# A change to a kernel

A Trainium2 kernel in Tile. Each change is traced through the code before it is run; then its result is given, and at the end why.

## The inputs

From the reference program:

~~~python
D_MODEL = 1024
BATCH = 1
SEQ = 1024
DEPTH = 1
EPS = 1e-6
POOL_WINDOWS = (2, 4, 8, 16)
N_POOL_GROUPS = len(POOL_WINDOWS)
POOL_WIDTH = D_MODEL // 2
POOL_GC = POOL_WIDTH // N_POOL_GROUPS
HEAD_DIM = 64
N_Q_HEADS = (D_MODEL // 2) // HEAD_DIM
N_KV_HEADS = 2
GROUP = N_Q_HEADS // N_KV_HEADS
ATTN_WIDTH = N_Q_HEADS * HEAD_DIM
KV_WIDTH = N_KV_HEADS * HEAD_DIM
WINDOW = 128
BLOCK = 128
NEG_INF = -1e30
ROPE_THETA = 500000.0
ROT_DIM = HEAD_DIM // 4
N_BRANCHES = 2
GATE_WIDTH = N_BRANCHES * D_MODEL
IN_SPLITS = (POOL_WIDTH, POOL_WIDTH + ATTN_WIDTH, POOL_WIDTH + ATTN_WIDTH + KV_WIDTH,
             POOL_WIDTH + ATTN_WIDTH + 2 * KV_WIDTH)
IN_WIDTH = POOL_WIDTH + ATTN_WIDTH + 2 * KV_WIDTH + GATE_WIDTH
D_FF = 4 * D_MODEL
kernel_name = "hybrid_pool_swa_sink_gated_block"
_drawn_inputs = setup_inputs
def setup_inputs(seed: int = 0) -> dict:
    key = jax.random.key(seed)
    ks = jax.random.split(key, 16)
    nrm = jax.random.normal
    f32 = jnp.float32
    def gain(k):
        return 1.0 + 0.1 * nrm(k, (DEPTH, D_MODEL), f32)
    return {
        "x": nrm(ks[0], (BATCH, SEQ, D_MODEL), f32),
        "g_mix_pre": gain(ks[1]),
        "w_in": nrm(ks[2], (DEPTH, D_MODEL, IN_WIDTH), f32) * D_MODEL ** -0.5,
        "b_in": 0.02 * nrm(ks[3], (DEPTH, IN_WIDTH), f32),
        "w_pool": nrm(ks[4], (DEPTH, N_POOL_GROUPS, POOL_GC, POOL_GC), f32) * POOL_GC ** -0.5,
        "pool_scale": 1.0 + 0.1 * nrm(ks[5], (DEPTH, POOL_WIDTH), f32),
        "attn_sinks": 0.5 * nrm(ks[6], (DEPTH, N_Q_HEADS), f32),
        "w_branch_pool": nrm(ks[7], (DEPTH, POOL_WIDTH, D_MODEL), f32) * POOL_WIDTH ** -0.5,
        "w_branch_attn": nrm(ks[8], (DEPTH, ATTN_WIDTH, D_MODEL), f32) * ATTN_WIDTH ** -0.5,
        "w_out": nrm(ks[9], (DEPTH, D_MODEL, D_MODEL), f32) * D_MODEL ** -0.5,
        "g_mix_post": gain(ks[10]),
        "g_mlp_pre": gain(ks[11]),
        "w_up": nrm(ks[12], (DEPTH, D_MODEL, D_FF), f32) * D_MODEL ** -0.5,
        "w_down": nrm(ks[13], (DEPTH, D_FF, D_MODEL), f32) * D_FF ** -0.5,
        "g_mlp_post": gain(ks[14]),
    }
def setup_inputs(seed=0):
    import zlib
    import numpy as np
    out = dict(_drawn_inputs(seed))
    spreads = {}
    factors = {'b_in': 3.3, 'attn_sinks': 8.0}
    for name, (base, spread) in spreads.items():
        noise = np.random.default_rng([zlib.crc32(name.encode()), seed]).standard_normal(out[name].shape)
        drawn = base * np.exp(spread * noise) if base else spread * noise
        out[name] = __import__('jax').numpy.asarray(drawn.astype(out[name].dtype))
    for name, factor in factors.items():
        out[name] = (out[name] * factor).astype(out[name].dtype)
    return out
~~~

## The kernel

This version passes the check below. Parts that the changes do not touch are left out, as marked.

~~~python
import numpy as np
from contextlib import ExitStack, nullcontext
import concourse.bass as bass
import concourse.tile as tile
from concourse import mybir
from concourse._compat import with_exitstack
F32 = mybir.dt.float32
F32R = mybir.dt.float32r
AF = mybir.ActivationFunctionType
ALU = mybir.AluOpType
AX = mybir.AxisListType
P = 128
S = 1024
D = 1024
NT = S // P
NK = D // P
# ... lines 17 to 19 left out
NH = 8
HD = 64
ROT = 16
THETA = 500000.0
F = 4096
NF = F // P
HEAD_ORDER = (0, 4, 1, 5, 2, 6, 3, 7)
# ... lines 27 to 44 stand in the diff
    cp = ctx.enter_context(tc.tile_pool(name="cp", bufs=1))
    bcp = ctx.enter_context(tc.tile_pool(name="bcp", bufs=2))
    st = ctx.enter_context(tc.tile_pool(name="st", bufs=3))
    wp = ctx.enter_context(tc.tile_pool(name="wp", bufs=6))
    sp = ctx.enter_context(tc.tile_pool(name="sp", bufs=3))
    psa_pool = tc.tile_pool(name="psa", bufs=1, space=bass.MemoryType.PSUM)
    psum = {"pool": psa_pool.__enter__(), "bufs": {"sc": 2, "mm": 4}}
    z_dram, y_dram, u_dram, s_dram = (spill[i:j] for i, j in ((0, 16), (16, 20), (20, 24), (24, 28)))
    cnt = [0]
    def nm(s):
        cnt[0] += 1
        return f"{s}_{cnt[0]}"
    def stage(shape):
        return st.tile([P] + shape, F32, tag="st", name=nm("st"))
    def wslot(shape):
        return wp.tile([P] + shape, F32R, tag="wh", name=nm("wh"))
    yp_pool = tc.tile_pool(name="yy", bufs=4, side="right")
    yy = yp_pool.__enter__()
    ga_ = ctx.enter_context(tc.tile_pool(name="ga", bufs=6))
    ap_pool = tc.tile_pool(name="ap", bufs=1)
    ap_ = ap_pool.__enter__()
    def at(tag, bufs, shape, dt=F32):
        return ap_.tile([P] + shape, dt, tag=tag, name=nm(tag), bufs=bufs)
    def bank(tag, shape=None):
        return psum["pool"].tile([P] + (shape or [512]), F32, tag=tag, name=nm(tag), bufs=psum["bufs"][tag])
    def small(n=8, tag="sm"):
        return sp.tile([P, n], F32, tag=tag, name=nm(tag))
    def flat(t):
        return t.rearrange("p a b -> p (a b)")
    def f32(ap):
        return ap.bitcast(F32)
    def split(hi, lo, src, eng=dve, first=None):
        if first is None:
            act.copy(hi, src)
        else:
            first.tensor_copy(hi, src)
        return eng.tensor_tensor(lo, src, f32(hi), ALU.subtract)
    def rsqrt(out_r, sums, n):
        s = small()
        act.activation(s[:, :n], sums, AF.Sqrt, scale=1.0 / D, bias=eps)
        ms = small()
        dve.tensor_scalar(ms[:, :n], sums, 1.0 / D, EPS, ALU.mult, ALU.add)
        r = small()
        dve.reciprocal(r[:, :n], s[:, :n])
        t = small()
        if n == 1:
            dve.scalar_tensor_tensor(t[:, :1], r[:, :1], r[:, :1], ms[:, :1], ALU.mult, ALU.mult)
        else:
            dve.tensor_tensor(t[:, :n], r[:, :n], r[:, :n], ALU.mult)
            dve.tensor_tensor(t[:, :n], t[:, :n], ms[:, :n], ALU.mult)
        dve.tensor_scalar(t[:, :n], t[:, :n], -0.5, 1.5, ALU.mult, ALU.add)
        dve.tensor_tensor(out_r, r[:, :n], t[:, :n], ALU.mult)
# ... lines 97 to 116 left out
    cst = cp.tile([P, C_N], F32, name="cst")
    vec = cp.tile([P, V_N], F32, name="vec")
    snk = cp.tile([P, NH], F32, name="snk")
    nsnk = cp.tile([P, NH], F32, name="nsnk")
    r1 = cp.tile([P, NT], F32, name="r1")
    eps = cp.tile([P, 1], F32, name="eps")
    zeros = nc.const_aps.tensor(0.0, [P, 512], F32).bitcast(F32R)
    ws_first = stage([768])
    nc.scalar.dma_start(ws_first[:, :512], w_qkv[0][:, :512])
    dve.memset(eps, EPS)
    pad = sp.tile([P, 32], F32, name="pad", bufs=1)
    dve.memset(pad, NEG)
    warm = small(1, "warm")
    act.activation(warm, eps, AF.Identity)
    ident = cst[:, C_ID:C_ID + P]
    from_prev = cst[:, C_MASK:C_MASK + P].bitcast(mybir.dt.uint32)
    own_t = cst[:, C_MASK + P:C_MASK + 2 * P]
    neg = pad[:, :1]
    def bcast(src, n):
        t = bcp.tile([P, 1024], F32, tag="bc", name=nm("bc"))
        nc.sync.dma_start(t[:, :n], src.unsqueeze(0).broadcast_to([P, n]))
        return t
    xpool = tc.tile_pool(name="xp", bufs=16, side="right", reuse_waits="tile")
# ... lines 140 to 223 stand in the diff
        a, b = pre[h] = stage([2, 2, 256]), stage([2, 2, 256])
        for t, c in ((a, 0), (b, 2)):
            for i in range(2):
                nc.sync.dma_start(t[:, i].rearrange("p m (k n) -> p m k n", n=P),
                                  w_ba[4 * h + i:4 * h + i + 3:2, :, c:c + 2, :].rearrange("m p k n -> p m k n"))
    def presum(h):
        (a11, a21), (a12, a22) = ([flat(t[:, i]) for i in range(2)] for t in pre[h])
# ... lines 231 to 239 left out
    def presum_store(h):
        a, b = pre.pop(h)
        for j, t in enumerate((b[:, 1], a[:, 0], b[:, 0], a[:, 1])):
            nc.sync.dma_start(s_dram[2 * h:2 * h + 2, :, 256 * j:256 * j + 256].rearrange("m p c -> p m c"), t)
    presum_load(0)
    khi = at("khi", 1, [S], F32R)
# ... lines 246 to 298 stand in the diff
    def wide(ap):
        return ap.unsqueeze(1).unsqueeze(1).broadcast_to([P, 2, 2, P])
    def score_all(n):
        for g in range(2):
            score(n, g)
    def score(n, g):
        qt = qts[n]
        k0 = max(n - 1, 0) * P
        nk = 2 * P if n else P
        if g == 0:
            scores[n] = at("s8", 3, [2, 4, P])
        s4 = scores[n][:, :, 2 * g:2 * g + 2, :]
        sb = bank("sc", [2, 2, 256])
        for i in range(2):
            m = 2 * g + i
            for j, (qx, kx) in enumerate(((0, klo), (1, khi), (0, khi))):
                for kv in range(2):
                    r = slice(kv * HD, (kv + 1) * HD)
                    pe.matmul(sb[:, kv, i, :nk], qt[r, qx, m * P:(m + 1) * P], kx[r, k0:k0 + nk],
                              start=j == 0, stop=j == 2)
        act.copy(s4, sb[:, :, :, nk - P:nk])
        prev[n, g] = s4, sb[:, :, :, :P] if n else wide(neg)
    prev, soft = {}, {}
    def score_prev(n, g):
        s4, other = prev.pop((n, g))
        dve.copy_predicated(s4, wide(from_prev), other)
    def softmax_max(n):
        s8 = scores[n].rearrange("p a b k -> p (a b) k")
# ... lines 327 to 331 left out
    def softmax_exp(n, heads):
        s8, nmx, es, den = soft[n]
# ... lines 334 to 337 left out
    def softmax_scale(n):
        s8, nmx, es, den = soft.pop(n)
# ... lines 340 to 343 left out
    def attend_t(n):
        s8 = scores.pop(n)
        pt = [at("s4", 4, [NH, P], F32R) for _ in range(2)]
        bs = bank("sc", [2, 4, P])
        for kv in range(2):
# ... lines 349 to 352 left out
    def attend_own(n):
        if n:
            pt = probs[n][0]
            pc = [at("s4", 4, [NH, P], F32R) for _ in range(2)]
            for t, s in zip(pc, pt):
                dve.tensor_tensor(t, f32(s), own_t.unsqueeze(1).broadcast_to([P, NH, P]), ALU.mult)
            probs[n] = pt, pc
    WINDOW = ((HD, 0), (3 * HD, 4 * HD))
    def attend_v(n):
        pt, pc = probs.pop(n)
        yt = yy.tile([P, 2, 512], F32, tag="y", name=nm("yt"))
        vp = ((vs[n - 1], pt), (dvs[n], pc)) if n else ((vs[0], pt),)
        yb = bank("sc", [2, 512])
        mms = [(kv, v, p, ph) for v, p in vp for ph in range(2) for kv in range(2)]
        for j, (kv, v, p, ph) in enumerate(mms):
            c = WINDOW[kv][ph]
            pe.matmul(yb[:, kv], v[:, c:c + P], p[ph][:, 4 * kv:4 * kv + 4].rearrange("p i q -> p (i q)"),
                      start=j < 2, stop=j >= len(mms) - 2)
        act.copy(flat(yt), flat(yb))
        for kv in range(2):
            attend_store(nc.sync, n, yt, kv, kv)
        halves[n] = yt
    halves = {}
    def attend_store(q, n, yt, kv, h, **how):
        q.dma_start(y_dram[:, kv * HD:(kv + 1) * HD, n * P:(n + 1) * P].rearrange("m p q -> p m q"),
                    yt[h * HD:(h + 1) * HD, kv, :].rearrange("p (m q) -> p m q", q=P), **how)
    def attend_sum(n):
# ... lines 380 to 390 stand in the diff
        hi, lo = wslot(shape), wslot(shape)
        split(hi, lo, ws)
        return hi, lo
    def mm_fm(bs, whi, wlo, rhs, nk):
        for k in range(nk):
            for th in range(2):
                for hl in range(2):
                    pe.matmul(bs[th], whi[:, k, :], rhs(k, hl, th), start=k == 0 and hl == 0, stop=False)
            for th in range(2):
                pe.matmul(bs[th], wlo[:, k, :], rhs(k, 0, th), start=False, stop=k == nk - 1)
    def xr(k, hl, th):
        return xs_[k][th][:, hl, :]
    OPERAND = {1: "B11", 2: "B21", 3: "B22", 4: "T4", 5: "T1", 6: "T2", 7: "T3"}
    class Pairs:
        def __init__(self, src, big, result, close_first, close0, close1, close_third):
            self.src, self.big, self.result = src, big, result
# ... lines 407 to 411 left out
        def load(self, f, t=None):
            t = stage([NK, P]) if t is None else t
            nc.sync.dma_start(t, self.src[f])
            self.raw[f] = t
        def operand(self, p, i):
            r0, r1_ = self.raw[2 * p], self.raw.get(2 * p + 1)
            if i in (5, 6, 3):
                if p not in self.sums:
                    self.sums[p] = ga_.tile([P, 2, 4, P], F32, tag="ga", name=nm("ws"))
                    dve.tensor_tensor(self.sums[p][:, 0], r1_[:, :4], r1_[:, 4:], ALU.add)
                src, s2 = self.sums[p][:, 0], self.sums[p][:, 1]
                if i == 6:
                    dve.tensor_tensor(s2, src, r0[:, :4], ALU.subtract)
                    src = s2
                elif i == 3:
                    src = r0[:, 4:]
                    dve.tensor_tensor(src, src, s2, ALU.subtract)
            elif i == 7:
                src = r0[:, :4]
                dve.tensor_tensor(src, r0[:, :4], r1_[:, :4], ALU.subtract)
            else:
                src = r0[:, :4] if i == 1 else r0[:, 4:] if i == 2 else r1_[:, 4:]
# ... lines 434 to 436 left out
        def both(self, p, i, j, src, tile_):
            hi, lo = tile_([2, 4, P]), tile_([2, 4, P])
# ... lines 439 to 442 left out
            t = self.sums[p] = ga_.tile([P, 2, 4, P], F32, tag="ga", name=nm("ws"))
# ... lines 444 to 457 left out
        def mm(self, b, p, i, kts=range(4), after=False):
# ... lines 459 to 472 left out
        def start(self, p, b, src=None):
# ... lines 474 to 534 left out
    def ar(shape):
        return ga_.tile([P] + shape, F32R, tag="ga", name=nm("ar"))
    def half(p, i):
        if i == 1:
            gt.f0[p] = ga_.tile([P, S], F32, tag="ga", name=nm("f0"))
# ... lines 540 to 549 left out
        act.copy(f[:, 512:] if i == 1 else f[:, :512], b)
        if i == 2:
            nc.sync.dma_start(f_spill(p), gt.f0.pop(p))
    def load_wb(gi):
        ws = stage([D])
        nc.sync.dma_start(ws, w_bp[gi])
        sc = vec[:, V_PS + gi:V_PS + gi + 1]
        def high():
            wb[gi] = wslot([D]), wslot([D])
            act.activation(wb[gi][0], ws, AF.Identity, scale=sc)
        def low():
            dve.scalar_tensor_tensor(wb[gi][1], ws, sc, f32(wb[gi][0]), ALU.mult, ALU.subtract)
        (lazy if gi > 1 else between[0]).extend((high, low))
    def wb_mm(gi):
        whi, wlo = wb[gi]
        t = ga_.tile([P, D], F32, tag="ga", name=nm("wt"))
        bs = [bank("mm") for _ in range(2)]
        for dj, b in enumerate(bs):
            if dj:
                yield 3 * 0.227
            for j, (ph, w) in enumerate(((0, whi), (1, whi), (0, wlo))):
                pe.matmul(b, wpts[0][:, ph, gi, :], w[:, dj * 512:(dj + 1) * 512], start=j == 0, stop=j == 2)
        for dj, b in enumerate(bs):
            act.copy(t[:, dj * 512:(dj + 1) * 512], b)
        nc.sync.dma_start(wbp_dram[:, :, gi, :].rearrange("m c n -> c m n"), t.rearrange("c (m n) -> c m n", n=P))
        yield 3 * 0.227
    wpts = []
    spilled = (8, 9, 0, 1, 2, 3, 4, 5)
# ... lines 578 to 603 stand in the diff
            if j == 0:
                between[0].append(lambda: gt.operand(*steps[1]))
                between[0].append(lambda: gt.operand(*steps[2]))
            between[0].append(lambda j=j: gt.operand(*steps[j + 3]))
            if i == 1:
                gt.load(2 * steps[j + 4][0])
# ... lines 610 to 612 left out
            yield from half(p, i)
            if j % 4 == 3:
                flush(lazy)
                yield from wb_mm(gi)
    stream = others()
    owed = [0.0]
    def fill(t):
        owed[0] += t
        while owed[0] > 0:
            c = next(stream, None)
            if c is None:
                owed[0] = 0.0
                return
            owed[0] -= c
    chains = {}
    def chain_start(gi):
        f = chains[gi][0]
        act.activation(f, f, AF.Identity, bias=vec[:, V_BU + gi:V_BU + gi + 1])
        chains[gi] = f, 1
    def chain_steps(gis):
        for gi in gis:
            f, step = chains[gi]
            w = WINDOWS[gi]
            if gi % 2 == 0:
                t = g32([S])
# ... lines 638 to 644 stand in the diff
            dve.tensor_copy(t[:, :step], f[:, :step])
            if step == 1:
                chain_u.append((gi, f))
            chains[gi] = t, 2 * step
    chain_u = []
    def chain_neg():
        if chain_u:
            gi, f = chain_u.pop(0)
            act.activation(f, f, AF.Identity, scale=-1.0 * WINDOWS[gi])
            nc.scalar.dma_start(u_dram[gi], f)
    pool_raw = {}
    def pool_diff(gi):
        w, (t, step) = WINDOWS[gi], chains.pop(gi)
        dve.scalar_tensor_tensor(t[:, :w - 1], t[:, :w - 1], 1.0 * w, cst[:, C_CNT:C_CNT + w - 1], ALU.mult, ALU.mult)
        nc.gpsimd.dma_start(t, u_dram[gi], accum_op=ALU.add)
        pool_raw[gi] = t
    def pool_split(gi, tile_):
        hi, lo = ysp[gi] = [flat(tile_([2, 512])) for _ in range(2)]
        t, r = pool_raw.pop(gi), 1.0 / WINDOWS[gi]
        act.activation(hi, t, AF.Identity, scale=r)
        dve.scalar_tensor_tensor(lo, t, r, f32(hi), ALU.mult, ALU.subtract)
    def gate_first(f, b):
        act.copy(f, b)
    def gate_close(m, f):
        gate_finish(m, f)
    def gate_finish(m, f):
        dve.tensor_tensor(f, f, rb, ALU.mult)
# ... lines 672 to 676 left out
        act.activation(f, f, AF.Sigmoid, bias=vec[:, V_BG + m:V_BG + m + 1])
# ... lines 678 to 682 left out
    def gate_result():
        return flat(yy.tile([P, 2, 512], F32, tag="y", name=nm("z")))
# ... lines 685 to 687 left out
    def load_x(kt, place):
        for k in (kt, 4 + kt):
            t = place()
            nc.sync.dma_start(t, xt[k])
            raw_x.setdefault(kt, []).append(t)
    def scale_gate(kt):
        a = raw_x[kt][0]
        act.activation(a, a, AF.Identity, scale=vec[:, V_G + kt:V_G + kt + 1])
    def sum_gate(kt):
        gb = vec[:, V_G + 4 + kt:V_G + 5 + kt]
        a0, a1, b0, b1 = (t[:, th * 512:(th + 1) * 512] for t in raw_x[kt] for th in range(2))
# ... lines 699 to 702 left out
    def split_gate(kt, place):
        for names, src in zip((("T1", "T3"), ("T4", "T2")), raw_x.pop(kt)):
            hi, lo = place(), place()
            split(flat(hi), flat(lo), src)
            for i, n in enumerate(names):
                gt.X[n][kt] = hi[:, i, :], lo[:, i, :]
    for kt in range(4):
        for n, (k, th) in (("B11", (kt, 0)), ("B21", (4 + kt, 0)), ("B22", (4 + kt, 1))):
# ... lines 711 to 744 stand in the diff
        softmax_exp(0, range(3, 8))
        score_prev(1, 0)
# ... lines 747 to 753 stand in the diff
        wpts.append(wpt)
        fill(3.7)
        for n in range(NT):
            attend_t(n)
            attend_own(n)
            if n == 0:
                presum(1)
            flush(due[0])
            if n + 1 < NT:
                early = 1.0 if n > 2 else 0.0
                softmax_exp(n + 1, range(4))
                fill(early)
                softmax_exp(n + 1, range(4, 8))
# ... lines 767 to 772 stand in the diff
                hurry[0] = False
            else:
                fill(4.0)
                split_gate(0, lambda: xp.tile([P, 2, 512], F32R, tag="x", name=nm("T")))
            if n == 6:
                scale_gate(0)
# ... lines 779 to 784 left out
            hurry[0] = n < NT - 3
            fill(1.2 if n < NT - 1 else 0.0)
            hurry[0] = False
            if n + 2 < NT:
                score_all(n + 2)
                if n == 0:
                    presum(1)
                score_prev(n + 2, 0)
                score_prev(n + 2, 1)
            if n == 2:
# ... lines 795 to 804 stand in the diff
            if n + 2 < NT:
                softmax_max(n + 2)
            if n:
                attend_sum(n - 1)
        gt.sums56(8)
        gt.sums37(8)
        fill(1e3)
# ... lines 812 to 816 left out
        attend_sum(NT - 1)
    ap_pool.__exit__(None, None, None)
    psa_pool.__exit__(None, None, None)
    psum["pool"] = ctx.enter_context(tc.tile_pool(name="ps", bufs=4, space=bass.MemoryType.PSUM,
                                                reuse_waits="tile"))
    psum["bufs"] = {"at": 4, "mm": 4}
    gp_pool = tc.tile_pool(name="gp", bufs=17, reuse_waits="tile")
# ... lines 824 to 828 left out
    def g_place():
        return g32([S])
    def load_f0(p):
        f = gt.f0[p] = ga_.tile([P, S], F32, tag="ga", name=nm("f0")) if 1 <= p <= 7 else g32([S])
# ... lines 833 to 835 left out
    def xp_tile(shape):
        return xp.tile([P] + shape, F32R, tag="x", name=nm("wx"))
# ... lines 838 to 840 left out
    with tc.manual_schedule(engines={mybir.EngineType.PE, mybir.EngineType.DVE, mybir.EngineType.Activation,
                                     mybir.EngineType.SP}):
        load_x(1, g_place)
        load_x(2, g_place)
        gt.m1(6, bank("mm"), ga_.tile([P, S], F32, tag="ga", name=nm("f0")))
        gt.split37(8, wslot)
        gt.split56(8, wslot)
        gt.m1(7, bank("mm"), ga_.tile([P, S], F32, tag="ga", name=nm("f0")))
# ... lines 849 to 859 left out
        held = g32([2, 512])
# ... lines 861 to 912 left out
    def attn_lo(name, o):
        hi, lo = attn[name]
# ... lines 915 to 922 left out
        act.activation(flat(t), flat(t), AF.Identity, scale=-1.0)
# ... lines 924 to 928 left out
    def yp_tile(shape):
        return xp.tile([P] + shape, F32R, tag="x", name=nm("yp"))
# ... lines 931 to 936 left out
    with tc.manual_schedule(engines=MANUAL):
# ... lines 938 to 942 left out
        gt.mm(gt.chain[0], 0, 6, after=True)
# ... lines 944 to 949 left out
        gt.mm(gt.chain[0], 0, 7, after=True)
# ... lines 951 to 1024 left out
        hi = wslot([NK, P])
        act.copy(flat(hi), flat(ba_sums[p]))
        ba_sums[p] = ba_sums[p], hi
    def ba_sums_lo(p):
        q, hi = ba_sums.pop(p)
        lo = wslot([NK, P])
        dve.tensor_tensor(flat(lo), flat(q), flat(f32(hi)), ALU.subtract)
        ba_put(p, (5, 6, 3, 7), hi, lo)
    def ba_mm(b, p, i, after=False):
# ... lines 1034 to 1044 left out
        ba_mm(b, p, 2, after=True)
        dve.tensor_tensor(z[:, U], z[:, U], b, ALU.mult)
    def ba_m6(p):
        ba_f[p] = ga_.tile([P, S], F32, tag="ga", name=nm("fv"))
# ... lines 1049 to 1061 left out
        ba_mm(b, p, 4, after=True)
# ... lines 1063 to 1065 left out
        ba_mm(b, p, 3, after=True)
        dve.tensor_tensor(f, f, b, ALU.add)
        dve.tensor_tensor(z[:, V], z[:, V], f, ALU.mult)
    with tc.manual_schedule(engines=MANUAL):
# ... lines 1070 to 1080 left out
        gt.mm(c, 6, 4, after=True)
# ... lines 1082 to 1084 left out
        gt.mm(e, 6, 3, after=True)
# ... lines 1086 to 1100 left out
        gt.mm(b7, 7, 4, after=True)
# ... lines 1102 to 1108 left out
        gt.mm(b5, 7, 3, after=True)
# ... lines 1110 to 1161 left out
        act.activation(dst, src, AF.Identity, scale=-1.0)
# ... lines 1163 to 1166 left out
    def merged(m):
        zp = zm[m]
        first, second = zp[:, :512], zp[:, 512:]
        if m < 4:
            if m % 2 == 0:
                s3raw.append(ga_.tile([P, 2, 512], F32, tag="ga", name=nm("s3")))
# ... lines 1173 to 1180 left out
    def sum4(k):
        first = zm[4 + k][:, :512]
# ... lines 1183 to 1185 left out
    def wo_split(name, c, src, tile_):
        hi, lo = tile_(name + "h"), tile_(name + "l")
# ... lines 1188 to 1199 left out
    def wo_early(name):
        return yy.tile([P, D], F32R, tag="y", name=nm(name))
    def wraw(shape):
        return wp.tile([P] + shape, F32, tag="wh", name=nm("qr"))
# ... lines 1204 to 1214 left out
        for th in range(2):
# ... lines 1216 to 1220 left out
    with tc.manual_schedule(engines=MANUAL):
# ... lines 1222 to 1251 left out
    xqpool = tc.tile_pool(name="xq", bufs=4, side="right", reuse_waits="tile")
    xq = xqpool.__enter__()
    opool = tc.tile_pool(name="wo", bufs=12, side="right", reuse_waits="tile")
# ... lines 1255 to 1258 left out
    junk_b = bcp.tile([P, D], F32, tag="bc", name="junk_b")
# ... lines 1260 to 1273 left out
    def wo_mm(bs, a, w, after=False):
# ... lines 1275 to 1330 left out
        tmp = ga_.tile([P, 2, 512], F32, tag="ga", name=nm("tt"))
# ... lines 1332 to 1334 left out
        act.activation(t3, b12, AF.Identity, scale=g1)
# ... lines 1336 to 1344 left out
    def both_splits(n1, n2, kt, src):
        hi, lo = (yy.tile([P, 2, 512], F32R, tag="y", name=nm(n1)) if kt == 0 else
                  fp.tile([P, 2, 512], F32R, tag="T", name=nm(n1)) for _ in range(2))
# ... lines 1348 to 1355 left out
    def up_close0(m, f):
        act.activation(f[:, 512:], f[:, 512:], AF.Relu)
        act.activation(f, f, AF.Square)
        def store():
# ... lines 1360 to 1363 left out
            s4 = (g32([S]) if m < 2 * NF0 else bcp.tile([P, S], F32, tag="bc", name=nm("s4")))
# ... lines 1365 to 1388 left out
            else:
                q.dma_start(fd[:, 0, :], f[:, :512])
                hi, lo = g[:, :512], f[:, 512:]
# ... lines 1392 to 1394 left out
            def last_part():
                hi, lo = s4[:, :512], s4[:, 512:]
# ... lines 1397 to 1425 left out
    with tc.manual_schedule(engines=MANUAL):
# ... lines 1427 to 1443 left out
        def s12(k):
            hi, lo = gr([D]), gr([D])
# ... lines 1446 to 1482 left out
    with tc.manual_schedule(engines={mybir.EngineType.PE}):
# ... lines 1484 to 1536 left out
    fpool = tc.tile_pool(name="fp", bufs=12, side="right", reuse_waits="tile")
# ... lines 1538 to 1552 left out
        up.m1(p, bank("mm"), bcp.tile([P, S], F32, tag="bc", name=nm("f0")) if p < 6 else None)
# ... lines 1554 to 1556 left out
    with tc.manual_schedule(engines={mybir.EngineType.PE}):
# ... lines 1558 to 1616 left out
    up.rest(0, ga_.tile([P, S], F32, tag="ga", name="f1_first"), b6, b7, bank("at"), done=(6, 7),
            b4=bank("mm"))
    for p in range(1, NP):
        first = p < NF0
# ... lines 1621 to 1670 left out
    rpool = tc.tile_pool(name="rp", bufs=16, side="right", reuse_waits="tile")
    rp = rpool.__enter__()
    dl = ctx.enter_context(tc.tile_pool(name="dl", bufs=16, reuse_waits="tile"))
# ... lines 1674 to 1683 left out
    def held(name, dt=F32):
# ... lines 1685 to 1690 left out
    def later(name, s_):
# ... lines 1692 to 1742 left out
        tt = res["T", s_] = (bcp.tile([P, 4, 256], F32, tag="bc", name=nm("T")) if s_ == NS - 1 else
                             dl.tile([P, 4, 256], F32, tag="x", name=nm("T"), bufs=9))
# ... lines 1745 to 1761 left out
    PARTS = {1: (0, 0, 2, 0), 2: (0, 2, 2, 2), 3: (1, 2, 2, 3), 4: (0, 3, 3, 3), 5: (1, 0, 3, 0), 6: (1, 1, 3, 2),
# ... lines 1763 to 1767 left out
    def quarters_mm(i, s_):
# ... lines 1769 to 1778 left out
        for q in order:
            fs, fk, ws, wk = PARTS[q]
            for t in range(2):
                for j, (fh, wh) in enumerate(PASSES):
                    pe.matmul(part[q][:, t, :], o[fs][fh][:, fk, t * P:(t + 1) * P], o[ws][wh][:, wk, :],
                              start=q not in onto and (s_, t, j) == (0, 0, 0), stop=(s_, t, j) == (NS - 1, 1, 2),
                              skip_group_check=q in onto)
# ... lines 1786 to 1802 left out
    def down_mm(i, s_, bs, after, order, last=(NS - 1, 1)):
# ... lines 1804 to 1810 left out
        squared.append(act.activation(junk, v, AF.Square, scale=ROOT_D, accum_out=sq[:, dj, n:n + 1]))
# ... lines 1812 to 1901 left out
        for name, first, n in LOADS:
# ... lines 1903 to 1938 left out
    def down_step(j, i, s_):
# ... lines 1940 to 1975 left out
        for t in range(4):
            if i == 1:
                act.copy(u[t], bs[t])
            elif i == 2:
                act.copy(c11[t], bs[t])
            elif i == 4:
                n = 4 + t
                late = [(s2, k2, t2) for s2, t2 in LATE_ORDER[t] for k2 in range(2)]
                if t == 3:
                    down_mm(i, s_, bs, False, late[:-2], late[-3])
                    with tc.manual_schedule(engines=CORE):
# ... lines 1987 to 1994 left out
    with tc.manual_schedule(engines={mybir.EngineType.DVE}):
        for j in range(1, AHEAD):
            operands(*steps[j])
        for j, step in enumerate(steps[:-1]):
            down_step(j, *step)
    down_step(len(steps) - 1, *steps[-1])
    rpool.__exit__(None, None, None)
def _layout(inputs):
    a = {k: np.asarray(v) for k, v in inputs.items()}
# ... lines 2004 to 2011 stand in the diff
    x = a["x"][0]
    consts = np.zeros((P, C_N), f)
    consts[:, C_ID:C_ID + P] = np.eye(P, dtype=f)
    consts[:, C_MASK:C_MASK + P] = np.triu(np.ones((P, P), f), 1)
# ... lines 2016 to 2023 stand in the diff
        b_in[:512].reshape(4, P).T,
# ... lines 2025 to 2030 stand in the diff
        ("x", x.reshape(NT, P, D)),
# ... lines 2032 to 2042 stand in the diff
        ("w_bp", a["w_branch_pool"][0].reshape(4, P, D)),
        ("w_ba", fm(a["w_branch_attn"][0].reshape(NH, HD, D)[list(HEAD_ORDER)].reshape(512, D), 8)),
        ("w_o", a["w_out"][0].reshape(NK, P, D)),
        ("w_up", fm(a["w_up"][0], NF)),
        ("w_dn", a["w_down"][0].reshape(NF, P, D)),
    ]
def kernel(**inputs):
# ... lines 2050 to 2053 left out
    for name, arr in _layout(inputs):
        arrays[f"in_{name}_dram"] = np.ascontiguousarray(arr)
        args.append(nc.dram_tensor(f"in_{name}_dram", arr.shape, F32, kind="ExternalInput").ap())
    x1 = nc.dram_tensor("x1_dram", (NT, P, D), F32, kind="Internal").ap()
    spill = nc.dram_tensor("spill_dram", (28, P, S), F32, kind="Internal").ap()
    wbp = nc.dram_tensor("wbp_dram", (8, P, 4, P), F32, kind="Internal").ap()
    fd = nc.dram_tensor("f_dram", (NF // 2, P, 9, 512), F32, kind="Internal").ap()
    out = nc.dram_tensor("out_0_dram", (NT, P, D), F32, kind="ExternalOutput").ap()
    with tile.TileContext(nc) as tc:
        block_kernel(tc, *args, x1, spill, wbp, fd, out)
    r = run_bass_kernel_spmd(nc, [arrays], core_ids=[0])
    return r.results[0]["out_0_dram"].reshape(1, S, D)
~~~

## The check

Each version is built for the chip and then run in the instruction-level simulator with its race detector on. The run must end, and the outputs must be finite and agree with the reference within bounds. A version can fail by a data race, a semaphore race, a deadlock, NaN or inf, wrong values, a read of memory that it has not written, or a refusal by the build. The simulator fills memory that was never written with NaN and refuses most reads of bytes that still belong to an earlier tile. Tile gives a tile its slot at its first write; tiles of one tag take their slots in the order in which the code first writes them, while other ready work may be reordered; a deadlock over slots is found when the kernel is built.

## Change 1, to the kernel above

~~~diff
--- before.py
+++ after.py
@@ -27,18 +27,17 @@
 PASSES = ((0, 0), (0, 1), (1, 0))
 C_ID = 0
 C_MASK = C_ID + P
-C_COS = C_MASK + 2 * P
-C_SIN = C_COS + NT * 8
-C_CNT = C_SIN + NT * 8
+C_CNT = C_MASK + 2 * P
 C_N = C_CNT + 16
 V_G = 0
 V_BU = V_G + 8
 V_BG = V_BU + 4
 V_PS = V_BG + 16
 V_ONE = V_PS + 4
-V_N = V_ONE + 1
+V_BQ = V_ONE + 1
+V_N = V_BQ + 6
 @with_exitstack
-def block_kernel(ctx: ExitStack, tc, xt, x, consts, vecs, sinks, b_qkv, g_post, g_mlp, g_mlp_post,
+def block_kernel(ctx: ExitStack, tc, xt, x, consts, vecs, sinks, rot, g_post, g_mlp, g_mlp_post,
                  w_qkv, w_u, w_g, w_pool, w_bp, w_ba, w_o, w_up, w_dn, x1_dram, spill, wbp_dram, f_dram, out):
     nc = tc.nc
     act, dve, pool, pe = nc.scalar, nc.vector, nc.gpsimd, nc.tensor
@@ -140,84 +139,90 @@
     xp = xpool.__enter__()
     xs_ = []
     wq, wkv = [], []
-    def mm_q(n, k, bq):
-        for j, (xh, h) in enumerate(PASSES):
-            pe.matmul(bq, xs_[k][n // 4][:, xh, n % 4 * P:(n % 4 + 1) * P], wq[k][:, h, :],
-                      start=k == 0 and j == 0, stop=k == NK - 1 and j == 2)
-    def bkv_of(n):
-        return bkv[n // 2 * 2][:, n % 2, :] if n < 4 else bkv[n][:, 0, :]
-    def mm_kv(n, k, joint=False):
-        for j, (xh, h) in enumerate(PASSES):
-            pe.matmul(bkv_of(n), xs_[k][n // 4][:, xh, n % 4 * P:(n % 4 + 1) * P],
-                      wkv[k // 2][:, h, k % 2, :], start=k == 0 and j == 0 and not (joint and n % 2),
-                      stop=k == NK - 1 and j == 2 and not (joint and n % 2 == 0))
-    bq01, bq23 = bank("sc", [2, 512]), bank("sc", [2, 512])
-    bq = {0: bq01[:, 0, :], 1: bq01[:, 1, :], 2: bq23[:, 0, :], 3: bq23[:, 1, :]}
+    def w_in_of(f, k, h):
+        return wq[k][:, h, f * P:(f + 1) * P] if f < 4 else wkv[k // 2][:, h, k % 2, (f - 4) * P:(f - 3) * P]
+    def mm_in(f, th, k, a=0, b=512):
+        for j, (wh, xh) in enumerate(PASSES):
+            pe.matmul(b_in[f, th][:, a:b], w_in_of(f, k, wh), xs_[k][th][:, xh, a:b],
+                      start=k == 0 and j == 0 and a == 0, stop=k == NK - 1 and j == 2, skip_group_check=b < 512 or a > 0)
+    b_in = {}
+    for f in (0, 2):
+        t = bank("sc", [2, 512])
+        b_in[f, 0], b_in[f + 1, 0] = t[:, 0, :], t[:, 1, :]
     bz = bank("mm")
-    bkv = {0: bank("mm", [2, 256]), 2: bank("mm", [2, 256])}
+    for f in (4, 5):
+        b_in[f, 0] = bank("mm")
     for j in range(9):
         pe.matmul(bz, zeros[:, :P], zeros, start=j == 0, stop=j == 8)
-    def scaled(t, xs, gk, th, a, b):
-        src = xs[:, th * 512 + a:th * 512 + b]
-        act.activation(t[:, 0, a:b], src, AF.Identity, scale=gk)
-        dve.scalar_tensor_tensor(t[:, 1, a:b], src, gk, f32(t[:, 0, a:b]), ALU.mult, ALU.subtract)
-    later = []
+    def scaled(k, th, xs, a=0, b=512):
+        t, gk = xs_[k][th], vec[:, V_G + k:V_G + k + 1]
+        act.activation(t[:, 0, a:b], xs[:, a:b], AF.Identity, scale=gk)
+        dve.scalar_tensor_tensor(t[:, 1, a:b], xs[:, a:b], gk, f32(t[:, 0, a:b]), ALU.mult, ALU.subtract)
     ssq = small()
-    def square_row(n):
-        t = at(*(("qkv", 3) if n % 2 == 0 else ("s4", 4)), [S])
+    def square_row(n, t):
         nc.sync.dma_start(t, x[n])
         act.activation(t, t, AF.Square, accum_out=ssq[:, n:n + 1])
-    for k in range(NK):
-        xs = at("s4", 4, [S])
-        ws = stage([768]) if k else ws_first
-        if k < 2:
+    rb = bcp.tile([P, 1024], F32, tag="bc", name="rb_all")
+    tv = bcp.tile([P, 1024], F32, tag="bc", name="tv")
+    def make_rb(th):
+        c, n = slice(th * 512, (th + 1) * 512), slice(4 * th, 4 * th + 4)
+        rsqrt(r1[:, n], ssq[:, n], 4)
+        row = z_dram[0][0][c]
+        nc.gpsimd.dma_start(row.rearrange("(n p) -> p n", p=P), r1[:, n])
+        nc.gpsimd.dma_start(rb[:, c], row.unsqueeze(0).broadcast_to([P, 512]))
+    with tc.manual_schedule(engines={mybir.EngineType.PE}):
+        for k in range(NK):
+            if k % 2 == 0:
+                xs = at("s4", 4, [S])
+                wkv.append(ga_.tile([P, 2, 2, 256], F32R, tag="ga", name=nm("wkv")))
+            xk = xs[:, k % 2 * 512:(k % 2 + 1) * 512]
+            ws = stage([768]) if k else ws_first
             if k == 0:
                 nc.sync.dma_start(vec, vecs)
-            for a, b in ((0, 256), (256, 512)) if k == 0 else ((0, 512),):
-                nc.sync.dma_start(xs[:, a:b], xt[k][:, a:b])
-            if k:
+                for a, b in ((0, 256), (256, 512)):
+                    nc.sync.dma_start(xk[:, a:b], xt[k][:, a:b])
+                nc.sync.dma_start(ws[:, 512:], w_qkv[k][:, 512:])
+            else:
+                nc.sync.dma_start(xk, xt[k][:, :512])
                 nc.sync.dma_start(ws, w_qkv[k])
+            xs_.append([xp.tile([P, 2, 512], F32R, tag="x", name=nm("x")) for _ in range(2)])
+            q = wslot([2, 512]) if k < 6 else ga_.tile([P, 2, 512], F32R, tag="ga", name=nm("wq"))
+            kv = wkv[-1]
+            wq.append(q)
+            if k == 0:
+                split(q[:, 0, :], q[:, 1, :], ws[:, :512], first=dve)
+                scaled(k, 0, xk, 0, 256)
+                scaled(k, 0, xk, 256, 512)
             else:
-                nc.sync.dma_start(ws[:, 512:], w_qkv[k][:, 512:])
-            later.append((k, xs))
-        else:
-            nc.sync.dma_start(xs, xt[k])
-            nc.sync.dma_start(ws, w_qkv[k])
-            if k == 2:
-                for i, t in later:
-                    nc.sync.dma_start(t[:, 512:], xt[i][:, 512:])
-        halves_ = [xp.tile([P, 2, 512], F32R, tag="x", name=nm("x")) for _ in range(2)]
-        gk = vec[:, V_G + k:V_G + k + 1]
-        q = wslot([2, 512]) if k < 6 else ga_.tile([P, 2, 512], F32R, tag="ga", name=nm("wq"))
-        if k % 2 == 0:
-            wkv.append(ga_.tile([P, 2, 2, 256], F32R, tag="ga", name=nm("wkv")))
-        kv = wkv[-1]
-        first = k == 0
-        if first:
-            split(q[:, 0, :], q[:, 1, :], ws[:, :512], first=dve)
-        for a, b in ((0, 256), (256, 512)) if first else ((0, 512),):
-            scaled(halves_[0], xs, gk, 0, a, b)
-        if not first:
-            split(q[:, 0, :], q[:, 1, :], ws[:, :512])
-        split(kv[:, 0, k % 2, :], kv[:, 1, k % 2, :], ws[:, 512:])
-        if k >= 2:
-            scaled(halves_[1], xs, gk, 1, 0, 512)
-        xs_.append(halves_)
-        wq.append(q)
+                scaled(k, 0, xk)
+                split(q[:, 0, :], q[:, 1, :], ws[:, :512])
+            split(kv[:, 0, k % 2, :], kv[:, 1, k % 2, :], ws[:, 512:])
+            if k == 0:
+                for a in (0, 256):
+                    for f in range(4):
+                        mm_in(f, 0, k, a, a + 256)
+            elif k < 6:
+                for f in range(4):
+                    mm_in(f, 0, k)
+            if k < 6:
+                for f in (4, 5):
+                    mm_in(f, 0, k)
+        for f in (4, 5, 0, 1, 2, 3):
+            for k in (6, 7):
+                mm_in(f, 0, k)
         for n in range(4):
-            mm_q(n, k, bq[n])
-        for n in range(4):
-            mm_kv(n, k, joint=True)
-        if k == 2:
-            for i, t in later:
-                scaled(xs_[i][1], t, vec[:, V_G + i:V_G + i + 1], 1, 0, 512)
-        if k >= 5:
-            square_row(k - 5)
-    for n in range(3, NT):
-        square_row(n)
+            square_row(n, at("qkv", 3, [S]) if n < 3 else at("s4", 4, [S]))
+        make_rb(0)
+        for k in range(NK):
+            if k % 2 == 0:
+                xs = flat(yy.tile([P, 2, 512], F32, tag="y", name=nm("xs")))
+            nc.sync.dma_start(xs[:, k % 2 * 512:(k % 2 + 1) * 512], xt[k][:, 512:])
+            scaled(k, 1, xs[:, k % 2 * 512:(k % 2 + 1) * 512])
+        for n in range(4, NT):
+            square_row(n, at("s8", 3, [2, 4, P]).rearrange("p a b k -> p (a b k)") if n < 7 else at("s4", 4, [S]))
+        make_rb(1)
     nc.sync.dma_start(cst, consts)
     nc.sync.dma_start(snk, sinks.unsqueeze(0).broadcast_to([P, NH]))
-    bq_b = bcast(b_qkv, 768)
     dve.tensor_scalar(nsnk, snk, -1.0, None, ALU.mult)
     pre = {}
     def presum_load(h):
@@ -246,53 +251,64 @@
     klo = at("klo", 1, [S], F32R)
     vs, dvs = {}, {}
     qts = {}
-    tfs = {}
-    def tf_of(n):
-        if n not in tfs:
-            tfs[n] = flat(yy.tile([P, 2, 512], F32, tag="y", name=nm("tf"))) if n in (2, 3, 7) else at("qkv", 3, [1024])
-        return tfs[n]
-    def pre_q(n):
-        dve.scalar_tensor_tensor(tf_of(n)[:, :512], bq[n], r1[:, n:n + 1], bq_b[:, :512], ALU.mult, ALU.add)
-    def pre_kv(n):
-        dve.scalar_tensor_tensor(tf_of(n)[:, 512:768], bkv_of(n), r1[:, n:n + 1], bq_b[:, 512:768], ALU.mult, ALU.add)
-    def rotate(n):
-        tf = tf_of(n)
-        t = tf[:, :768].rearrange("p (h d) -> p h d", d=HD)
-        c = cst[:, C_COS + 8 * n:C_COS + 8 * n + 8].unsqueeze(1).unsqueeze(1).broadcast_to([P, 10, 2, 8])
-        s = cst[:, C_SIN + 8 * n:C_SIN + 8 * n + 8].unsqueeze(1).unsqueeze(1).broadcast_to([P, 10, 2, 8])
-        rot = t[:, :10, :ROT].rearrange("p h (a b) -> p h a b", a=2)
-        a = tf[:, 768:928].rearrange("p (h a b) -> p h a b", a=2, b=8)
-        b = sp.tile([P, 10, 2, 8], F32, tag="rb", name=nm("rb"), bufs=1)
-        eng = pool if n else dve
-        eng.tensor_tensor(a, rot, c, ALU.mult)
-        eng.tensor_tensor(b, rot, s, ALU.mult)
-        eng.tensor_tensor(rot[:, :, 0, :], a[:, :, 0, :], b[:, :, 1, :], ALU.subtract)
-        eng.tensor_tensor(rot[:, :, 1, :], a[:, :, 1, :], b[:, :, 0, :], ALU.add)
-    vfs = {}
+    raw_r, raw_q = {}, {}
+    def raw_in(th):
+        raw_r[th] = at("qkv", 3, [2, 512])
+        raw_q[th] = (yy.tile([P, 2, 512], F32, tag="y", name=nm("q")) if th else at("qkv", 3, [2, 512]),
+                     at("qkv", 3, [2, 512]))
+    def raw_of(f, th):
+        return raw_r[th][:, f - 4, :] if f > 3 else raw_q[th][f // 2][:, f % 2, :]
+    def close_in(f, th):
+        t = raw_of(f, th)
+        dve.tensor_tensor(t, b_in.pop((f, th)), rb[:, th * 512:(th + 1) * 512], ALU.mult)
+        act.activation(t, t, AF.Identity, bias=vec[:, V_BQ + f:V_BQ + f + 1])
+    NR = 80
+    tables, turned, raw_k = {}, {}, {}
+    def load_table(th):
+        tables[th] = at("s4", 4, [2, 512])
+        nc.sync.dma_start(tables[th][:NR], rot[th])
+    def turn(th, eng):
+        t, tab = raw_r[th][:NR], tables.pop(th)
+        turned[th] = [at("s4", 4, [2, 512])[:NR] for _ in range(2)]
+        for i, o in enumerate(turned[th]):
+            eng.tensor_tensor(o, t, tab[:NR, i, :].unsqueeze(1).broadcast_to([NR, 2, 512]), ALU.mult)
+    def turn_end(th, eng):
+        t, (a, b) = raw_r[th][:NR], turned.pop(th)
+        eng.tensor_tensor(t[:, 0], a[:, 0], b[:, 1], ALU.subtract)
+        eng.tensor_tensor(t[:, 1], a[:, 1], b[:, 0], ALU.add)
+    MOVES = ((0, 0, 16, 56), (1, 0, 8, 48), (1, 8, 16, 72))
+    def rows_in(q, th, dst, m):
+        for i, a, b, to in MOVES:
+            q.dma_start(dst[to:to + b - a], raw_r[th][16 * m + a:16 * m + b, i, :])
+    def keys_rest(q, th):
+        t = raw_k[th] = at("s4", 4, [512])
+        q.dma_start(t[:48], raw_r[th][NR:, 0, :])
+        q.dma_start(t[NR:], raw_r[th][NR:, 1, :])
+    def values_out(q, th, m):
+        q.dma_start(tv[32 * m:32 * m + 32, th * 512:(th + 1) * 512], raw_of(m, th)[48:80])
+    def split_k(th):
+        c = slice(th * 512, (th + 1) * 512)
+        split(khi[:, c], klo[:, c], raw_k.pop(th))
     def split_v(src, tag, bufs):
         t = at(tag, bufs, [6, HD], F32R)
         pool.memset(f32(t[:, ::5, :]), 0.0)
         split(t[:, 1::3, :], t[:, 2:4, :], src, pool, pool)
         return flat(t)
-    def post_qkv(n):
-        tf = tfs.pop(n)
-        t = tf[:, :768].rearrange("p (h d) -> p h d", d=HD)
-        bt, bk = bank("mm"), bank("mm")
-        for m in range(4):
-            pe.transpose(bt[:, m * P:(m + 1) * P], tf[:, m * P:(m + 1) * P], ident)
-        pe.transpose(bk[:, :P], tf[:, 512:640], ident)
-        qt = at("qt", 2, [2, 512], F32R)
-        split(qt[:, 0, :], qt[:, 1, :], bt)
-        ks = slice(n * P, (n + 1) * P)
-        split(khi[:, ks], klo[:, ks], bk[:, :P])
-        qts[n] = qt
-        vf = at("vf", 3, [2, HD])
-        pool.tensor_copy(vf, t[:, 10:12, :])
-        vfs[n] = vf
+    def split_q(n):
+        qt = qts[n] = at("qt", 2, [2, 512], F32R)
+        for i, src in enumerate(raw_q[n // 4]):
+            hi, lo = (qt[:, h, i * 256:(i + 1) * 256].rearrange("p (m k) -> p m k", k=P) for h in range(2))
+            split(hi, lo, src[:, :, n % 4 * P:(n % 4 + 1) * P])
+    def post_v(n):
+        b = bank("mm")
+        t = tv[:, n * P:(n + 1) * P]
+        pe.transpose(b[:, :P], t, ident)
+        act.copy(t, b[:, :P])
+        vf, old = (tv[:, i * P:(i + 1) * P].rearrange("p (h d) -> p h d", d=HD) for i in (n, max(n - 1, 0)))
         vs[n] = split_v(vf, "v", 4)
         if n:
             dv = at("df", 1, [2, HD])
-            pool.tensor_tensor(dv, vf, vfs.pop(n - 1), ALU.subtract)
+            pool.tensor_tensor(dv, vf, old, ALU.subtract)
             dvs[n] = split_v(dv, "dv", 3)
     scores = {}
     SCALE = HD ** -0.5
@@ -380,11 +396,6 @@
         yt = halves.pop(n)
         for kv in range(2):
             attend_store(nc.gpsimd, n, yt, kv, 1 - kv, accum_op=ALU.add)
-    rb = bcp.tile([P, 1024], F32, tag="bc", name="rb_all")
-    def make_rb():
-        row = z_dram[0][0]
-        nc.sync.dma_start(row.rearrange("(n p) -> p n", p=P), r1)
-        nc.sync.dma_start(rb, row.unsqueeze(0).broadcast_to([P, S]))
     def load_w(src, shape):
         ws = stage(shape)
         nc.sync.dma_start(ws, src)
@@ -578,26 +589,28 @@
     def f_spill(p):
         return u_dram[2 * p - 16] if p > 7 else z_dram[2 * p]
     def others():
-        for n in range(4, NT):
-            bq[n] = bank("mm")
+        raw_in(1)
+        for f in (4, 5, 0, 1, 2, 3):
+            b_in[f, 1] = bank("mm")
             for k in range(NK):
-                mm_q(n, k, bq[n])
-                if n == NT - 1 and k == 3:
+                mm_in(f, 1, k)
+                if f == 3 and k == 3:
                     flush(between[0])
                     flush(between[1])
                 if k == NK - 1:
-                    pre_q(n)
+                    close_in(f, 1)
+                    if f == 5:
+                        keys_rest(nc.sync, 1)
+                        turn(1, pool)
+                        turn_end(1, pool)
+                        rows_in(nc.sync, 1, raw_k[1], 4)
+                    elif f < 4:
+                        values_out(nc.sync, 1, f)
+                        rows_in(nc.sync, 1, raw_of(f, 1), f)
                 yield 3 * 0.227
-            if n == 5:
+            if f == 2:
                 gt.load(2 * spilled[0])
                 between[0].append(lambda: gt.operand(spilled[0], 1))
-            bkv[n] = bank("mm", [1, 256])
-            for k in range(NK):
-                mm_kv(n, k)
-                if k == NK - 1:
-                    pre_kv(n)
-                    rotate(n)
-                yield 3 * 0.12
         gt.load(2 * spilled[1])
         steps = [(p, i) for p in spilled + (6, 7) for i in (1, 2)]
         for j, (p, i) in enumerate(steps[:16]):
@@ -638,7 +651,7 @@
             elif 2 * step < w:
                 t = ga_.tile([P, S], F32, tag="ga", name=nm("t"))
             elif gi == 1:
-                t = bq_b
+                t = tv
             else:
                 t = gate_result()
             dve.tensor_tensor(t[:, step:], f[:, step:], f[:, :S - step], ALU.add)
@@ -711,34 +724,42 @@
             gt.X[n][kt] = xs_[k][th]
     LOW, HIGH = range(4), range(4, 8)
     with tc.manual_schedule(engines={mybir.EngineType.PE, mybir.EngineType.DVE, mybir.EngineType.Activation}):
-        rsqrt(r1, ssq[:, :NT], NT)
-        make_rb()
+        raw_in(0)
+        load_table(0)
+        close_in(4, 0)
+        close_in(5, 0)
+        turn(0, dve)
+        keys_rest(nc.sync, 0)
+        load_table(1)
+        for m in (0, 1):
+            close_in(m, 0)
+            values_out(nc.scalar, 0, m)
+        turn_end(0, dve)
+        rows_in(nc.sync, 0, raw_k[0], 4)
+        for m in (2, 3):
+            close_in(m, 0)
+            values_out(nc.scalar, 0, m)
+        for m in (0, 1):
+            rows_in(nc.sync, 0, raw_of(m, 0), m)
+        for m in (2, 3):
+            rows_in(nc.scalar, 0, raw_of(m, 0), m)
         act.activation(warm, r1[:, :1], AF.Exp)
-        for n in range(4):
-            pre_kv(n)
-        pre_q(0)
-        rotate(0)
-        fill(5.7)
-        pre_q(1)
-        rotate(1)
-        pre_q(2)
-        rotate(2)
-        pre_q(3)
-        rotate(3)
-        post_qkv(0)
-        fill(3.2)
+        fill(5.4)
+        split_k(0)
+        split_q(0)
+        fill(3.4)
         score_all(0)
         presum(0)
         score_prev(0, 0)
         score_prev(0, 1)
         softmax_max(0)
-        fill(1.7)
-        post_qkv(1)
+        post_v(0)
+        split_q(1)
+        fill(2.2)
         presum(0)
         wps = stage([4, P])
         nc.sync.dma_start(wps, w_pool)
         presum_load(1)
-        fill(0.7)
         softmax_exp(0, range(3))
         fill(2.5)
         score_all(1)
@@ -747,7 +768,7 @@
         score_prev(1, 1)
         fill(0.7)
         softmax_scale(0)
-        post_qkv(2)
+        post_v(1)
         softmax_max(1)
         wpt = yy.tile([P, 2, 4, P], F32R, tag="y", name="wpt")
         split(wpt[:, 0], wpt[:, 1], wps)
@@ -767,6 +788,8 @@
                 softmax_scale(n + 1)
                 if n != 2:
                     flush(lazy)
+                if n + 2 < NT:
+                    split_q(n + 2)
                 fill((5.0 if n == 1 else 4.4) - early)
                 hurry[0] = True
                 fill(1.4)
@@ -795,10 +818,11 @@
                 flush(lazy)
             flush(due[1])
             fill({5: 2.0, 6: 2.6, 7: 0.0}.get(n, 0.6))
-            if n + 3 < NT:
-                post_qkv(n + 3)
+            if n + 2 < NT:
+                post_v(n + 2)
             if n == 4:
                 load_x(0, lambda: at("qkv", 3, [S]))
+            if n == 5:
                 gt.load(16, at("qkv", 3, [NK, P]))
             if n == 6:
                 gt.load(17, yy.tile([P, NK, P], F32, tag="y", name="r17"))
@@ -2004,8 +2028,14 @@
     f = np.float32
     c = np.ascontiguousarray
     w_in, b_in = a["w_in"][0], a["b_in"][0]
-    q = w_in[:, 512:1024].reshape(D, NH, HD)[:, HEAD_ORDER, :].reshape(D, 512)
-    bq = b_in[512:1024].reshape(NH, HD)[list(HEAD_ORDER)].reshape(512)
+    def tiles(w):
+        q, k, v = w[:, :512].reshape(-1, NH, HD), w[:, 512:640].reshape(-1, 2, HD), w[:, 640:]
+        ts = [np.concatenate([q[:, m, ROT:], v[:, 32 * m:32 * m + 32], q[:, 4 + m, ROT:]], axis=1) for m in range(4)]
+        h = ROT // 2
+        for g, (i, j) in enumerate(((slice(0, h), slice(h, ROT)), (slice(h, ROT), slice(0, h)))):
+            ts.append(np.concatenate([p for m in range(4) for p in (q[:, m, i], q[:, 4 + m, j])]
+                                     + [k[:, 0, i], k[:, 1, j], k[:, g, ROT:]], axis=1))
+        return np.concatenate(ts, axis=1)
     def fm(w, nm_):
         kk = w.shape[0] // P
         return c(w.reshape(kk, P, nm_, P).transpose(2, 1, 0, 3))
@@ -2016,8 +2046,9 @@
     consts[:, C_MASK + P:C_MASK + 2 * P] = np.triu(np.ones((P, P), f))
     inv = f(THETA) ** (-np.arange(0, ROT, 2, dtype=f) / f(ROT))
     ang = np.arange(S, dtype=f)[:, None] * inv[None, :].astype(f)
-    for col, t in ((C_COS, np.cos(ang)), (C_SIN, np.sin(ang))):
-        consts[:, col:col + NT * 8] = t.reshape(NT, P, 8).transpose(1, 0, 2).reshape(P, NT * 8)
+    cos, sin = (np.tile(t(ang).T, (10, 1)).astype(f) for t in (np.cos, np.sin))
+    sin *= np.where(np.arange(80) // 8 % 2, f(-1.0), f(1.0))[:, None]
+    rot = np.stack([np.stack([t[:, 512 * i:512 * i + 512] for t in (cos, sin)], axis=1) for i in range(2)])
     consts[:, C_CNT:C_CNT + 16] = (f(1.0) / np.arange(1, 17, dtype=f))[None, :]
     vecs = np.concatenate([
         a["g_mix_pre"][0].reshape(8, P).T,
@@ -2025,6 +2056,7 @@
         b_in[1280:].reshape(16, P).T,
         a["pool_scale"][0].reshape(4, P).T,
         np.ones((P, 1), f),
+        tiles(b_in[None, 512:1280]).reshape(6, P).T,
     ], axis=1)
     return [
         ("xt", c(x.T).reshape(NK, P, S)),
@@ -2032,11 +2064,11 @@
         ("consts", consts),
         ("vecs", c(vecs)),
         ("sinks", c(a["attn_sinks"][0])),
-        ("b_qkv", c(np.concatenate([bq, b_in[1024:1280]]))),
+        ("rot", c(rot)),
         ("g_post", a["g_mix_post"][0]),
         ("g_mlp", a["g_mlp_pre"][0]),
         ("g_mlp_post", a["g_mlp_post"][0]),
-        ("w_qkv", c(np.concatenate([q, w_in[:, 1024:1280]], axis=1)).reshape(NK, P, 768)),
+        ("w_qkv", c(tiles(w_in[:, 512:1280])).reshape(NK, P, 768)),
         ("w_u", fm(w_in[:, :512], 4)),
         ("w_g", fm(w_in[:, 1280:], 16)),
         ("w_pool", c(a["w_pool"][0].transpose(2, 0, 1))),
~~~

### Trace

Step 1. The diff, in order.
- Constants: the cos and sin columns leave `consts`, so `C_CNT` moves to `C_MASK + 2 * P`. `vecs` gains six columns at `V_BQ`.
- The signature takes `rot` in place of `b_qkv`.
- Input projection: output becomes feature-major, in banks `b_in[f, th]`. `bq`/`bkv` go; `sc` gives two double banks, and `mm` gives `bz` plus two.
- `scaled` and `square_row` change signature. `make_rb(th)` runs twice on halves of `r1`, `ssq`, `rb` and `z_dram[0][0]`. `tv` takes the other `bc` slot.
- `raw_in`, `close_in`, `turn`, `rows_in`, `keys_rest`, `values_out`, `split_q`, `split_k` and `post_v` replace `pre_*`, `rotate` and `post_qkv`. Their tags are `qkv`, `s4`, `y`, `qt`, in `post_v` also `v`, `df` and `dv`, and `mm` for its bank.
- The old `make_rb` goes; `others()` computes half 1; the chain for `gi == 1` ends in `tv`.
- The schedule calls change, and so does the host layout.

Step 2. Does the rotary layout agree with the moves? In tile 4, rows 16m..16m+7 hold head m's first half and rows 16m+8..16m+15 hold head 4+m's second half; tile 5 holds the complements. The table negates sin on odd groups of eight rows. `t[:, 0] = a0 - b1` gives x1·cos − x2·sin for head m, and x2·cos + x1·sin for head 4+m. `t[:, 1] = a1 + b0` gives the complements. Both are right.

`MOVES` puts tile 0's sixteen rows at 56..71, tile 1's first eight at 48..55 and its last eight at 72..79. A query tile then reads rest, second, first for head m, and second, first, rest for head 4+m. Keys go through the same `MOVES` with m = 4 (rows 64..79), and `keys_rest` fills 0..47 and 80..127. Dot products see one common order, so the layout holds.

Step 3. Are the values saved before rows 48..79 are overwritten? `values_out(nc.scalar, 0, m)` is traced before `rows_in(..., raw_of(m, 0), m)` for each m, and in `others()` `values_out(nc.sync, 1, f)` stands directly before `rows_in`. Tile tracks the write-after-read on the tile, so order follows trace order. `tv` gets rows 32m..32m+31 for m = 0..3, all 128, before `post_v` transposes it.

Step 4. PSUM flags at k = 0. `start=k == 0 and j == 0 and a == 0` clears the whole bank on the a = 0 half. The a = 256 half then finds clear bits, overwrites at j = 0 and accumulates at j = 1, 2. The Trainium skill's PSUM page says `first_mm` clears the 2 KiB bank's bits over the written quadrants, so the values are right. How the builder's group check treats k = 1 after skipped matmuls is not printed; no finding is drawn from it.

Step 5. Bank count: two `sc` double banks are 4 banks, `mm` has 4, 8 in all as before. At the start `bz` and b_in[4,0], b_in[5,0] use three `mm` banks. This fits.

Step 6. Tag `sm`. `sp` has `bufs=3`, and `small(n=8, tag="sm")` passes no other count. `ssq = small()` takes the tag's first tile, written first by `accum_out=ssq[:, n:n + 1]` of `square_row(0, ...)`; `warm` has its own tag. `make_rb(0)` then calls `rsqrt(r1[:, n], ssq[:, n], 4)`, which makes s, ms, r and t, four more tiles of `sm`.

Before the change, `rsqrt(r1, ssq[:, :NT], NT)` ran once. With three slots: ssq in 0, s in 1, ms in 2. The write of ms is the last read of ssq, so ssq is released and r takes slot 0. After the reciprocal s is free, and t takes slot 1. That closes.

After the change ssq is not finished at that point. The code later runs `for n in range(4, NT): square_row(n, ...)`, writing ssq columns 4..7, and `make_rb(1)` reads `ssq[:, 4:8]`. The release of ssq waits for all of these.

Step 7. By hand for `make_rb(0)`, three slots:
- ssq: slot 0, held until the ms instruction of `make_rb(1)`.
- s: slot 1, held until `dve.reciprocal(r[:, :n], s[:, :n])` has read it.
- ms: slot 2, held until `dve.tensor_tensor(t[:, :n], t[:, :n], ms[:, :n], ALU.mult)`, which needs t, which needs r.
- r: its first write is that reciprocal. No slot is free. Slot 1 comes free only after this same instruction, slot 2 only after t, slot 0 only after `make_rb(1)`.

Can `make_rb(1)` go ahead and free ssq? Its reads of ssq are the Sqrt that first-writes a new s and the `tensor_scalar` that first-writes a new ms. Both belong to `sm`, and first writes of one tag follow code order, so they come after r and t of `make_rb(0)`. Reordering the squares of rows 4..7 forward does not help, since the final reads still stand behind r. The cycle is r → ssq's slot → second s and ms → r. No schedule breaks it.

Is another count for `sm` set in the diff? No hunk changes `sp`, `small`, `ssq` or `rsqrt`, and all four are printed.

Step 8. Remaining places, briefly.
- `z_dram[0][0][c]` is 512 long and viewed as [128, 4], matching `r1[:, n]`.
- `turn(1, pool)` touches SBUF only, legal for GpSimd. `close_in` has one PSUM input, legal for VectorE.
- `tv` as the `gi == 1` chain target needs post_v(7) to be traced first; post_v(7) is at n = 5. The chain calls are in lines left out, so this is not judged.
- `qkv` with three slots: the half-0 squares of rows 0..2 end before `raw_in(0)` writes; half 1 waits for half-0 tiles that `split_q` frees.

Step 9. Weighing. The layout, value moves and flags hold on paper. The four scratch tiles of `rsqrt` beside a still-live `ssq` exceed the three `sm` slots on every schedule, and this is met while Tile allocates slots, before any simulation. The forecast is a slot deadlock found at build, with r of `make_rb(0)` waiting for a slot that only later work can free.

Verdict before the run: it deadlocks (chance of passing: 4 in 100).

### Result

The version deadlocked.

~~~text
DeadlockException: Deadlock detected!
Tile v_180_1208 (needed by I-1209, InstMemset from kernel.py::294) is waiting for a slot of tag 'v' of pool 'ap' (bufs=4); all of that tag's slots are held by v_106_723, v_124_888, v_153_1056, v_93_615.
Tile dv_182_1214 (needed by I-1215, InstMemset from kernel.py::294) is waiting for a slot of tag 'dv' of pool 'ap' (bufs=3); all of that tag's slots are held by dv_108_729, dv_126_894, dv_155_1062.
Tile sm_54_396 (needed by I-397, InstReciprocal from kernel.py::87) is waiting for a slot of tag 'sm' of pool 'sp' (bufs=3); all of that tag's slots are held by sm_52_392, sm_53_394, sm_8_112.
Tile st_100_659 (needed by I-661, InstDMACopy from kernel.py::232) is waiting for a slot of tag 'st' of pool 'st' (bufs=3); all of that tag's slots are held by st_68_462, st_69_463, st_99_657.
If the tiles on a line above must be live at the same time, raise bufs= for their tag or give some of them another tag.
  line 2094, in kernel: with tile.TileContext(nc) as tc:
~~~

## Trying a fix

Steps 6 and 7 found it: sm_54_396, r at I-397, waits behind sm_52_392, sm_53_394 and sm_8_112 (s, ms, ssq). A separate tag for `ssq` frees its `sm` slot. The change also never calls `split_k(1)`, leaving keys 512..1023 unwritten; that call is added.

~~~diff
--- before.py
+++ after.py
@@ -159,5 +159,5 @@
         act.activation(t[:, 0, a:b], xs[:, a:b], AF.Identity, scale=gk)
         dve.scalar_tensor_tensor(t[:, 1, a:b], xs[:, a:b], gk, f32(t[:, 0, a:b]), ALU.mult, ALU.subtract)
-    ssq = small()
+    ssq = small(tag="ssq")
     def square_row(n, t):
         nc.sync.dma_start(t, x[n])
@@ -775,4 +775,5 @@
         wpts.append(wpt)
         fill(3.7)
+        split_k(1)
         for n in range(NT):
             attend_t(n)
~~~

With `ssq` apart, s, ms and r fit the three `sm` slots, and t takes the slot of s. By the fill totals `raw_k[1]` exists before the loop, and `split_k(1)` releases its `s4` slot before `attend_own(1)` needs four. The new tag costs a few hundred bytes at most. The `y` slots, the reuse of `tv` in left-out chain calls and the PSUM groups at k = 0 remain risks, so a pass is only somewhat likely. Chance of passing: 62 in 100.

The patched version stopped with an error in the simulator.

~~~text
RuntimeError: I-176: start=False matmul into sc_3_98 outside an open accumulation group in that PSUM bank (none started, already stopped, or the data belongs to another group): missing start=True?
~~~

### A second try, on top of the first

The slot deadlock is gone, so the first cause was right; a PSUM fault that it hid now shows. I-176, with `start=False`, finds no open group in `sc_3_98`. `mm_in` splits tiles 0 to 3 at k = 0 into columns 0 to 255 and 256 to 511. Both halves pass `skip_group_check`, so likely the `start=True` of the first half opened no checked group. At k = 1 the same bank gets a full-width matmul with `start=False` and the check on, and is refused. All four tiles share the slip. A repair must open each group with a checked matmul that covers all its columns. One full-width call at k = 0 does so, and the skip can then leave `mm_in` altogether.

~~~diff
--- before.py
+++ after.py
@@ -142,8 +142,8 @@
     def w_in_of(f, k, h):
         return wq[k][:, h, f * P:(f + 1) * P] if f < 4 else wkv[k // 2][:, h, k % 2, (f - 4) * P:(f - 3) * P]
-    def mm_in(f, th, k, a=0, b=512):
+    def mm_in(f, th, k):
         for j, (wh, xh) in enumerate(PASSES):
-            pe.matmul(b_in[f, th][:, a:b], w_in_of(f, k, wh), xs_[k][th][:, xh, a:b],
-                      start=k == 0 and j == 0 and a == 0, stop=k == NK - 1 and j == 2, skip_group_check=b < 512 or a > 0)
+            pe.matmul(b_in[f, th], w_in_of(f, k, wh), xs_[k][th][:, xh, :],
+                      start=k == 0 and j == 0, stop=k == NK - 1 and j == 2)
     b_in = {}
     for f in (0, 2):
@@ -198,13 +198,6 @@
                 split(q[:, 0, :], q[:, 1, :], ws[:, :512])
             split(kv[:, 0, k % 2, :], kv[:, 1, k % 2, :], ws[:, 512:])
-            if k == 0:
-                for a in (0, 256):
-                    for f in range(4):
-                        mm_in(f, 0, k, a, a + 256)
-            elif k < 6:
-                for f in range(4):
-                    mm_in(f, 0, k)
             if k < 6:
-                for f in (4, 5):
+                for f in range(6):
                     mm_in(f, 0, k)
         for f in (4, 5, 0, 1, 2, 3):
~~~

Each of the six half-0 groups now opens with one full-width `start=True` matmul and closes at k = 7, all under the check; half 1 already ran that way. The products and their order over k stay the same, and no slot is added. The split loads and `scaled` calls remain, and the matmul waits for both. What stays open is a later fault that this stop hid: uninitialised reads, races or wrong values. Chance of passing: 69 in 100.

The patched version passed the check.

The run confirms that the four hunks of the two patches together cure the faults for the check; the patched version was not run on a chip. `split_k(1)` was not tested alone. The second patch gives up the half-width start at k = 0. "A repair must open each group with a checked matmul that covers all its columns" is too strict: the starting `mm_kv` set `start` on one half only and passed.

## Why change 1 failed

The deciding rule is from the code and the check: `sp` has `bufs=3`, and slots are taken at first write in code order. The starting kernel protected the same `ssq = small()` line by calling `rsqrt` on it once, after every square, so `ssq` died before `r`.

The second rule is the simulator's: a matmul with `start=False` and the group check on needs an accumulation group already open in its PSUM bank. By the Trainium skill's PSUM page, the halves would still have summed rightly, as step 4 argues. So the second patch meets the simulator's rule for groups and mends no wrong sum. It changed the width and the skip together, so its run does not tell which of the two the check refused. A third slip shows in the code: `score` reads all of `khi` and `klo`, and each half needs its own `split_k` call.

On a chip. The build stops while the instructions are being ordered, so no program exists and nothing reaches a chip.

The trace in hindsight. The forecast of a slot deadlock at build was right, and steps 6 and 7 decided it.

Step 4 is right about the values but calls the group check the builder's and drew no finding on it. The check that refused the version once the deadlock was gone is the simulator's. Step 2 follows the keys through `MOVES` and `keys_rest`, but no step asks where `split_k` is called for half 1.

Step 8 is only partly right in "half-0 tiles that `split_q` frees": `split_q` reads only the two `raw_q[0]` tiles. `raw_r[0]`, one of the three `qkv` tiles, is last read by `rows_in`. The `tv` chain order, which step 8 left unjudged, is unchanged in the patched version, which passed.

Step 9 reaches the right conclusion but counts loosely in "four scratch tiles of `rsqrt` beside a still-live `ssq`": at most three scratch tiles are live at once, so the peak is four with `ssq`, against three slots.

To carry over. When a helper that runs once is split into two calls around further writes of its input, count the live tiles of the shared tag at the first call, with that input still holding a slot. Then check that every step of the first half has its counterpart for the second.
